# A change to a kernel

A Trainium2 kernel in raw Bass. Each change is traced through the code before it is run; then its result is given, and at the end why.

## The inputs

From the reference program:

~~~python
D_MODEL = 1024
BATCH = 1
SEQ = 1024
DEPTH = 2
ROPE_THETA = 10000.0
NORM_EPS = 1e-6
Q_BLOCK = 128
DIFF_HEADS = 4
DIFF_HEAD_DIM = 64
DIFF_QK_WIDTH = DIFF_HEADS * 2 * DIFF_HEAD_DIM
DIFF_WIDTH = DIFF_HEADS * 2 * DIFF_HEAD_DIM
DIFF_SUBLN_EPS = 1e-5
MLA_HEADS = 4
MLA_NOPE_DIM = 64
MLA_ROPE_DIM = 32
MLA_V_DIM = 64
MLA_Q_RANK = 256
MLA_KV_RANK = 128
MLA_WIDTH = MLA_HEADS * MLA_V_DIM
RET_HEADS = 4
RET_QK_DIM = 64
RET_V_DIM = 64
RET_CHUNK = 128
RET_QK_WIDTH = RET_HEADS * RET_QK_DIM
RET_WIDTH = RET_HEADS * RET_V_DIM
RET_GN_EPS = 1e-6
MIX_WIDTH = DIFF_WIDTH + MLA_WIDTH + RET_WIDTH
IN_SIZES = (DIFF_QK_WIDTH, DIFF_QK_WIDTH, DIFF_WIDTH,
            MLA_Q_RANK, MLA_KV_RANK, MLA_ROPE_DIM,
            RET_QK_WIDTH, RET_QK_WIDTH, RET_WIDTH, RET_WIDTH)
IN_COLS = sum(IN_SIZES)
FFN_HIDDEN = -(-8 * D_MODEL // (3 * 256)) * 256
kernel_name = "hybrid_diff_mla_retention_block"
_drawn_inputs = setup_inputs
def setup_inputs(seed: int = 0) -> dict:
    key = jax.random.key(seed)
    ks = jax.random.split(key, 24)
    f32 = jnp.float32
    L = DEPTH
    def dense(k, shape, fan_in):
        return jax.random.normal(k, shape, f32) * (fan_in ** -0.5)
    def gain(k, shape):
        return 1.0 + 0.01 * jax.random.normal(k, shape, f32)
    x = jax.random.normal(ks[0], (BATCH, SEQ, D_MODEL), f32)
    positions = (jnp.arange(SEQ, dtype=jnp.int32)[None, :]
                 + jax.random.randint(ks[1], (BATCH, 1), 0, 1024, dtype=jnp.int32))
    return {
        "x": x,
        "positions": positions,
        "attn_norm": gain(ks[2], (L, D_MODEL)),
        "w_in": dense(ks[3], (L, D_MODEL, IN_COLS), D_MODEL),
        "diff_lam_q1": 0.1 * jax.random.normal(ks[4], (L, DIFF_HEAD_DIM), f32),
        "diff_lam_k1": 0.1 * jax.random.normal(ks[5], (L, DIFF_HEAD_DIM), f32),
        "diff_lam_q2": 0.1 * jax.random.normal(ks[6], (L, DIFF_HEAD_DIM), f32),
        "diff_lam_k2": 0.1 * jax.random.normal(ks[7], (L, DIFF_HEAD_DIM), f32),
        "diff_subln": gain(ks[8], (L, 2 * DIFF_HEAD_DIM)),
        "mla_q_norm": gain(ks[9], (L, MLA_Q_RANK)),
        "mla_w_uq": dense(ks[10], (L, MLA_Q_RANK, MLA_HEADS * (MLA_NOPE_DIM + MLA_ROPE_DIM)), MLA_Q_RANK),
        "mla_kv_norm": gain(ks[11], (L, MLA_KV_RANK)),
        "mla_w_ukv": dense(ks[12], (L, MLA_KV_RANK, MLA_HEADS * (MLA_NOPE_DIM + MLA_V_DIM)), MLA_KV_RANK),
        "ret_gn_w": gain(ks[13], (L, RET_WIDTH)),
        "ret_gn_b": 0.01 * jax.random.normal(ks[14], (L, RET_WIDTH), f32),
        "w_out": dense(ks[15], (L, MIX_WIDTH, D_MODEL), MIX_WIDTH),
        "ffn_norm": gain(ks[16], (L, D_MODEL)),
        "w_gate": dense(ks[17], (L, D_MODEL, FFN_HIDDEN), D_MODEL),
        "w_up": dense(ks[18], (L, D_MODEL, FFN_HIDDEN), D_MODEL),
        "w_down": dense(ks[19], (L, FFN_HIDDEN, D_MODEL), FFN_HIDDEN),
        "final_norm": gain(ks[20], (D_MODEL,)),
    }
def setup_inputs(seed=0):
    import zlib
    import numpy as np
    out = dict(_drawn_inputs(seed))
    spreads = {}
    factors = {'attn_norm': 3.706,
     'diff_subln': 7.842,
     'mla_q_norm': 8.0,
     'mla_kv_norm': 8.0,
     'ret_gn_w': 8.0,
     'ret_gn_b': 8.0,
     'ffn_norm': 6.233,
     'final_norm': 5.914}
    for name, (base, spread) in spreads.items():
        noise = np.random.default_rng([zlib.crc32(name.encode()), seed]).standard_normal(out[name].shape)
        drawn = base * np.exp(spread * noise) if base else spread * noise
        out[name] = jnp.asarray(drawn.astype(out[name].dtype))
    for name, factor in factors.items():
        out[name] = (out[name] * factor).astype(out[name].dtype)
    return out
~~~

## The kernel

This version passes the check below. Parts that the changes do not touch are left out, as marked.

~~~python
import math
from contextlib import ExitStack
import numpy as np
import concourse.bass as bass
from concourse import mybir
F32 = mybir.dt.float32
F32R = mybir.dt.float32r
I32 = mybir.dt.int32
ALU = mybir.AluOpType
ACT = mybir.ActivationFunctionType
AX_X = mybir.AxisListType.X
P = 128
# ... lines 13 to 15 left out
T = SEQ // P
KD = D // P
DESC = range(T - 1, -1, -1)
DIFF_HEADS, DIFF_DIM = 4, 64
MLA_HEADS, NOPE, ROPE, MLA_V = 4, 64, 32, 64
MLA_QK = NOPE + ROPE
Q_RANK, KV_RANK = 256, 128
RET_HEADS, RET_DIM = 4, 64
RET_PAIRS = RET_HEADS // 2
# ... lines 25 to 29 left out
RET_W = RET_HEADS * RET_DIM
# ... lines 31 to 33 left out
COL_RET = COL_MLA + MLA_COLS
# ... lines 35 to 40 left out
CH_DIFF, CH_MLA, CH_UKV, CH_RET, CH_OUT, CHUNKS = 0, 4, 5, 6, 8, 10
Z_MLA, Z_RET, Z_UNITS = 4 * T, 5 * T, 7 * T
ROPE_RET = 4 * T
ATT_UNITS = DIFF_HEADS * T + MLA_HEADS * T
def groups_of_four(t):
    return (t + 4) // 4
PT_RINGS = sum(groups_of_four(t) for t in range(T))
RING = 2 * KD + 4 * (T + PT_RINGS) + (T + 4 * (T + PT_RINGS)) + 2 * T + 2 * 2 * KD
PARTS = 4
# ... lines 50 to 54 left out
def diff_rings():
    ring, after = 2 * KD, {}
    for a in DIFF_STEPS:
# ... lines 58 to 63 left out
        for u in diff_transposes(a)[len(early):]:
            ring += 1
            after[u] = ring
# ... lines 67 to 73 stand in the diff
    s_exp=2 * DIFF_HEADS * T + MLA_HEADS * T,
    inv_sum=ATT_UNITS, lam_ratio=DIFF_HEADS * T, p_ready=DIFF_HEADS * T, pv_done=ATT_UNITS, o_free=ATT_UNITS,
    o_sq=DIFF_HEADS * T, o_ms=3 * DIFF_HEADS * T, o_rr=DIFF_HEADS * T, o_out=ATT_UNITS,
# ... lines 77 to 83 stand in the diff
    fg_in0=32 * GROUPS, fg_in1=32 * GROUPS, fd_in=16 * GROUPS, f_hi=3 * GROUPS, f_lo=3 * GROUPS,
    gu_done=4 * GROUPS, f_silu=4 * GROUPS, f_mul=4 * GROUPS, f_ahi=4 * GROUPS, f_act=4 * GROUPS,
# ... lines 86 to 112 left out
def hybrid_block_kernel(nc, x, positions, attn_norm, w_in, diff_lam_q1, diff_lam_k1, diff_lam_q2, diff_lam_k2,
# ... lines 114 to 121 left out
    KB = 1024
    HT, WSLOT, XREG, EREG, MREG, CREG = 0, 64 * KB, 128 * KB, 160 * KB, 176 * KB, 200 * KB
    def sb(name, shape, dt, at):
        return nc.alloc_sbuf_tensor_at(name, shape, dt, offset=base + at)
    ht_hi = sb("ht_hi", [P, KD, SEQ], F32R, HT)
    ht_lo = sb("ht_lo", [P, KD, SEQ], F32R, HT + 32 * KB)
    def weight(name, shape, at):
        size = 4 * int(np.prod(shape[1:]))
        return (sb(name + "_hi", shape, F32R, at), sb(name + "_lo", shape, F32R, at + size),
                sb(name + "_raw", shape, F32, at + size))
    slots = [WSLOT, WSLOT + 32 * KB]
    w_diff = [weight(f"w_diff{i}", [P, KD, 3 * P], slots[i]) for i in range(2)]
# ... lines 134 to 140 stand in the diff
    X = sb("X", [P, T, D], F32, XREG)
    mixed_rows = sb("mixed_rows", [P, T, D], F32, XREG)
# ... lines 143 to 150 left out
    m_v = sb("m_v", [P, T, MLA_HEADS, 2, MLA_V], F32R, XREG + 16 * KB)
# ... lines 152 to 155 left out
    mpt_hi = [pt_hi, sb("mpt_hi1", [P, T, P], F32R, slots[1])]
    mpt_lo = [pt_lo, sb("mpt_lo1", [P, T, P], F32R, slots[1] + 4 * KB)]
    rope_a = [sb(f"rope_a{i}", [P, 4, 2, 32], F32, MREG + (8 + i) * KB) for i in range(2)]
    rope_b = [sb(f"rope_b{i}", [P, 4, 2, 32], F32, MREG + (10 + i) * KB) for i in range(2)]
# ... lines 160 to 166 stand in the diff
    cn = sb("cn", [P, 3, P], F32, EREG)
    ct_hi = sb("ct_hi", [P, 3, P], F32R, EREG + 1536)
# ... lines 169 to 176 left out
    gn_b = sb("gn_b", [P, RET_W], F32, EREG + 3 * KB)
    rt_hi = [sb(f"rt_hi{i}", [P, 3, P], F32R, EREG + 4 * KB + 1536 * i) for i in range(2)]
# ... lines 179 to 199 stand in the diff
    act_lo = sb("act_lo", [P, GM, SEQ], F32R, EREG + 8 * KB)
    f_gate = [sb(f"f_gate{i}", [P, 512], F32, MREG + 2 * i * KB) for i in range(2)]
# ... lines 202 to 231 left out
    xz = small(2, 4)
    cd = small(2)
    lam_const = small(2)
    m_mx = [keep(f"m_mx{i}", [P, MLA_V]) for i in range(2)]
# ... lines 236 to 247 left out
    inv_sum = small(4, 2)
# ... lines 249 to 256 left out
    bn = small(2, 2, 6)
# ... lines 258 to 266 left out
    with ctx:
        ctx.enter_context(nc.allow_non_contiguous_dma(reason="columns of gains and positions, a few KB"))
        banks = ctx.enter_context(nc.psum_tensor("banks", [P, 8, 512], F32))
        S = {name: ctx.enter_context(nc.semaphore(name)) for name in PER}
# ... lines 271 to 273 left out
        SCORE = [banks[:, 0:2, :].rearrange("p b n -> p (b n)"), banks[:, 2:4, :].rearrange("p b n -> p (b n)")]
        Z_BANK, O_BANK = 4, 7
# ... lines 276 to 279 left out
        RET_INNER, RET_STATE, RET_OUT = (0, 1), 7, (2, 3)
        def tokens(t, n=1):
            return slice(t * P, (t + n) * P)
        def tile_of(unit):
            return T - 1 - unit % T
        DIFF_UNITS = DIFF_HEADS * T
        qk_ring = diff_rings()
# ... lines 287 to 294 stand in the diff
            sp.dma_start(consts[:], const_dram).then_inc(S["const_in"], 16)
            sp.dma_start(ident[:], const_dram[:, C_IDENT:C_IDENT + P]).then_inc(S["const_in"], 16)
            sp.dma_start(xz[:], const_dram[:, C_XZ:C_XZ + 8]).then_inc(S["const_in"], 16)
# ... lines 298 to 302 left out
            with sp.Fori(0, DEPTH) as L:
# ... lines 304 to 311 left out
                def load_columns(chunk, w, starts, width):
# ... lines 313 to 323 stand in the diff
                sp.wait_ge(S["gu_done"], L * PER["gu_done"] + GU_CREDIT)
                load_diff(0)
                sp.wait_ge(S["fd_done"], L * PER["fd_done"] + D_CREDIT)
# ... lines 327 to 352 left out
                sp.wait_ge(S["z_done"], L * PER["z_done"] + Z_MLA + T)
                load_ret(0)
                for h in range(MLA_HEADS):
# ... lines 356 to 372 stand in the diff
                    arrives(X[:, 4 * half:4 * half + 4, :], x_dram.rearrange("(t p) d -> p t d", p=P)[:, 4 * half:4 * half + 4, :],
# ... lines 374 to 399 left out
        def _(pe):
# ... lines 401 to 404 left out
            def products(bank, pairs, first=True, last=True):
                mm = None
                for i, (lhsT, rhs) in enumerate(pairs):
                    mm = pe.matmul(bank, lhsT, rhs, start=first and i == 0, stop=last and i == len(pairs) - 1)
                return mm
            def split(a, b):
                return [(a[0], b[0]), (a[0], b[1]), (a[1], b[0])]
            with pe.Fori(0, DEPTH) as L:
# ... lines 413 to 432 left out
                def project(u, t, chunk, w, n, parts=(0, 1)):
                    if 0 in parts:
                        pe.wait_ge(S["w_hi"], L * PER["w_hi"] + PARTS * (chunk + 1))
                        pe.wait_ge(S["w_lo"], L * PER["w_lo"] + chunk + 1)
                        if u == Z_MLA:
                            pe.wait_ge(S["o_free"], L * PER["o_free"] + DIFF_UNITS)
                        if T < u <= Z_MLA or u >= Z_MLA + T:
                            pe.wait_ge(S["z_free"], L * PER["z_free"] + u)
                        elif u >= 2:
                            pe.wait_ge(S["z_free"], L * PER["z_free"] + u - 1)
                    bank = banks[:, z_bank(u), 0:n]
                    for part in parts:
                        pairs = [pair for k in range(part * KD // 2, (part + 1) * KD // 2) for pair in
                                 split((ht_hi[:, k, tokens(t)], ht_lo[:, k, tokens(t)]), (w[0][:, k, :], w[1][:, k, :]))]
                        mm = products(bank, pairs, first=part == 0, last=part == 1)
                    if 1 in parts:
                        mm.then_inc(S["z_done"], 1)
# ... lines 450 to 477 left out
                def weighted(bank, hi, lo, v, width):
                    for kb, v_kb in enumerate(v):
                        pe.matmul(bank[:, 0:2 * width], hi[:, kb, :], v_kb.rearrange("p c d -> p (c d)"), start=kb == 0, stop=False)
                        mm = pe.matmul(bank[:, 0:width], lo[:, kb, :], v_kb[:, 0, :], start=False, stop=kb == len(v) - 1)
                    mm.then_inc(S["pv_done"], 1)
# ... lines 483 to 566 left out
                def mla_probs(a):
                    if 0 <= a < MLA_UNITS:
                        pe.wait_ge(S["s_exp"], L * PER["s_exp"] + 2 * DIFF_UNITS + a + 1)
                        transpose_probs(mexpo[a % 2], tile_of(a))
                        mp_ring[a] = ring[0]
                def mla_output(a):
# ... lines 573 to 583 stand in the diff
                    if u >= 1:
# ... lines 585 to 587 left out
                    if u >= 1:
# ... lines 589 to 600 stand in the diff
                def ret_transpose(p, t):
                    n = p * T + t
                    pe.wait_ge(S["r_xz"], L * PER["r_xz"] + n + 1)
# ... lines 604 to 610 left out
                def ret_inner(p, t):
# ... lines 612 to 615 left out
                    hi, lo = rt_hi[n % 2], rt_lo[n % 2]
                    for j in range(2):
                        at_ = slice(64 * j, 64 * j + 64)
                        mm = products(banks[:, RET_INNER[j], 0:P], split((hi[at_, 1, :], lo[at_, 1, :]), (hi[at_, 0, :], lo[at_, 0, :])))
                    mm.then_inc(S["ri_done"], 1)
                    if t < T - 1:
# ... lines 622 to 661 stand in the diff
                ring_empty()
# ... lines 663 to 669 stand in the diff
                    for t in range(T):
# ... lines 671 to 673 left out
                        pairs = [pair for k in range(KD) for pair in
# ... lines 675 to 710 left out
        def _(act):
# ... lines 712 to 718 left out
            with act.Fori(0, DEPTH) as L:
                ring = [0]
                def round_ring():
                    ring[0] += 1
# ... lines 723 to 729 stand in the diff
                    act.wait_ge(S[ready], L * PER[ready] + n)
# ... lines 731 to 734 left out
                def high_rows(gain):
                    for half in range(2):
                        for k in range(KD):
                            r = round_ring()
                            act.activation(ht_hi[:, k, tokens(4 * half, 4)], banks[:, NORM_BANKS[r % 4], :], ACT.Copy,
                                           scale=gain[:, k:k + 1] if gain is not None else 1.0).then_inc(S["tr_hi"], 1)
                def weights(chunk, parts=range(PARTS)):
                    if chunk < CH_MLA:
                        w, n = w_diff[chunk % 2], 3 * (chunk // 2 + 1)
                    elif chunk == CH_MLA:
                        w, n = w_mla, 7
                    elif chunk == CH_UKV:
# ... lines 747 to 755 stand in the diff
                weights(0)
# ... lines 757 to 863 left out
                for a in MLA_STEPS:
                    if 0 <= a - 1 < MLA_UNITS:
                        high_probs(DIFF_UNITS + a - 1, tile_of(a - 1), mpt_hi[(a - 1) % 2], 1)
                    if a + T < MLA_UNITS:
# ... lines 868 to 885 stand in the diff
                        act.wait_ge(S["ri_done"], L * PER["ri_done"] + n - 1)
# ... lines 887 to 898 left out
                def ret_inner(n):
# ... lines 900 to 902 left out
                    act.activation(r_at_hi[:], r_at[:], ACT.Copy).then_inc(S["r_athi"], 1)
# ... lines 904 to 910 stand in the diff
                    if 1 <= n <= RET_UNITS:
                        ret_high_k(n - 1)
# ... lines 913 to 922 stand in the diff
                    act.wait_ge(S[f"fg_in{m}"], L * PER[f"fg_in{m}"] + 32)
                    act.activation(w_gu[m][0][:], w_gu[m][2][:], ACT.Copy).then_inc(S["f_hi"], 1)
# ... lines 925 to 948 left out
        def _(dve):
# ... lines 950 to 975 left out
            with dve.Fori(0, DEPTH) as L:
# ... lines 977 to 1017 left out
                def rotate(z, a, b, t):
                    dve.tensor_tensor(a[:].rearrange("p v s d -> p (v s) d"), z.rearrange("p (v d) -> p v d", d=32),
                                      cos_d[:, t, :].unsqueeze(1).to_broadcast([P, 8, 32]), ALU.mult)
                    return dve.tensor_tensor(b[:], z.rearrange("p (v s d) -> p v s d", v=4, s=2)[:, :, ::-1, :],
                                             sin_d[:, t].unsqueeze(1).to_broadcast([P, 4, 2, 32]), ALU.mult)
# ... lines 1023 to 1029 left out
                    rotate(bank[:, 0:2 * P], rope_a[u % 2], rope_b[u % 2], tile_of(u)).then_inc(S["rope_ab"], 1)
# ... lines 1031 to 1072 left out
                def take_output(dst, bank, width):
                    dve.tensor_reduce(dst, bank[:, 0:2 * width].rearrange("p (c d) -> p d c", c=2), AX_X, ALU.add).then_inc(S["o_free"], 1)
# ... lines 1075 to 1133 left out
                def mla_sum(a):
                    if 0 <= a < MLA_UNITS:
                        dve.wait_ge(S["s_exp"], L * PER["s_exp"] + 2 * DIFF_UNITS + a + 1)
                        if a >= 4:
                            dve.wait_ge(S["o_out"], L * PER["o_out"] + DIFF_UNITS + a - 3)
                        dve.reciprocal(inv_sum[:, a % 4, 0:1], exp_sum[:, a % 2, 0:1]).then_inc(S["inv_sum"], 1)
                def mla_take(a):
# ... lines 1141 to 1147 stand in the diff
                    if u < T:
                        mla_latents(u)
# ... lines 1150 to 1155 stand in the diff
                        low_probs(tile_of(a - 1), mpt_hi[(a - 1) % 2], mpt_lo[(a - 1) % 2])
                    if a + T < MLA_UNITS:
# ... lines 1158 to 1174 stand in the diff
                    r = low_ring()
                    dve.tensor_tensor(rt_lo[n % 2][:].rearrange("p b n -> p (b n)"), banks[:, TR_BANKS[r % 2], 0:3 * P],
                                      rt_hi[n % 2][:].rearrange("p b n -> p (b n)").bitcast(F32), ALU.subtract).then_inc(S["tr_free"], 1)
                def ret_inner(n):
# ... lines 1179 to 1184 left out
                    dve.tensor_tensor(r_at[:].rearrange("p (j n) -> p j n", j=2), banks[:, 0:2, 0:P], decay[:, p, :].rearrange("p (j n) -> p j n", j=2), ALU.mult).then_inc(S["r_at"], 1)
                    if n % T < T - 1:
# ... lines 1187 to 1191 left out
                        if n % T == 0:
                            st = dve.tensor_copy(r_st[:], banks[:, RET_STATE, 0:P])
                        else:
                            st = dve.scalar_tensor_tensor(r_st[:], r_st[:], cd[:, p:p + 1], banks[:, RET_STATE, 0:P], ALU.mult, ALU.add)
                        st.then_inc(S["r_st"], 1)
# ... lines 1197 to 1204 stand in the diff
                    for j in range(2):
                        st = dve.bn_aggr(mv[:, b, j, :], bn[:, b, j, :])
                    st.then_inc(S["r_mv"], 1)
                def ret_normed(n):
                    b = n % 2
                    dve.wait_ge(S["r_rstd"], L * PER["r_rstd"] + n + 1)
# ... lines 1211 to 1217 stand in the diff
                    if 2 <= n < RET_UNITS + 2:
                        ret_inner(n - 2)
# ... lines 1220 to 1265 left out
        def _(pool):
# ... lines 1267 to 1270 left out
            with pool.Fori(0, DEPTH) as L:
# ... lines 1272 to 1282 left out
                def weights(chunk, parts=range(PARTS)):
                    if chunk == CH_UKV:
                        pool.wait_ge(S["w_hi"], L * PER["w_hi"] + PARTS * (chunk + 1))
                        pool.tensor_tensor(w_uq[1][:], w_uq[2][:], w_uq[0][:].bitcast(F32), ALU.subtract)
# ... lines 1287 to 1293 stand in the diff
                        k = slice(i * step, (i + 1) * step)
                        st = pool.tensor_tensor(w[1][:, k, :], w[2][:, k, :], w[0][:, k, :].bitcast(F32), ALU.subtract)
                        if i == PARTS - 1:
                            st.then_inc(S["w_lo"], 1)
                weights(0)
                inverse_roots(0)
                def rotation(n, a, b, dst, copies):
                    pool.wait_ge(S["rope_ab"], L * PER["rope_ab"] + n + 1)
                    a, b = (x[:].rearrange("p v s d -> p v (s d)").unsqueeze(2).to_broadcast([P, 4, copies, 64]) for x in (a, b))
                    return pool.tensor_tensor(dst[:] if copies > 1 else dst[:].unsqueeze(2), a, b, ALU.add)
# ... lines 1304 to 1325 left out
                    pool.tensor_tensor(d_mx[a % 2][:], d_mx[a % 2][:], subln[:], ALU.mult).then_inc(S["o_out"], 1)
# ... lines 1327 to 1336 left out
                        pool.tensor_scalar(w_ukv[2][:], w_ukv[2][:], kv_gain[:], None, ALU.mult).then_inc(S["w_gain"], 1)
# ... lines 1338 to 1361 left out
                for s in range(T + 1):
                    if s < T:
                        mla_roots(T - 1 - s)
                    if s >= 1:
                        mla_q_rotation(T - s)
                for a in range(MLA_UNITS):
                    pool.wait_ge(S["inv_sum"], L * PER["inv_sum"] + DIFF_UNITS + a + 1)
                    pool.wait_ge(S[f"mix_out{a % 2}"], L * PER[f"mix_out{a % 2}"] + 16 * ((DIFF_UNITS + a) // 2))
# ... lines 1370 to 1390 stand in the diff
                    pool.tensor_tensor(rk_lo[b][:], r_xzt[b][:, 2:4, :].rearrange("p a d -> p (a d)"), rk_hi[b][:].bitcast(F32), ALU.subtract)\
                        .then_inc(S["r_kzlo"], 1)
                def ret_inner(n):
                    pool.wait_ge(S["r_athi"], L * PER["r_athi"] + n + 1)
                    pool.tensor_tensor(r_at_lo[:], r_at[:], r_at_hi[:].bitcast(F32), ALU.subtract).then_inc(S["r_atlo"], 1)
                    if n % T < T - 1:
# ... lines 1397 to 1403 stand in the diff
                    pool.sem_inc(S["passed"], 1)
                    pool.tensor_scalar(r_ms[:, b, :], mv[:, b, :, 1], GN_EPS, None, ALU.add).then_inc(S["r_ms"], 1)
                    pool.wait_ge(S["r_ms"], L * PER["r_ms"] + n + 1)
                    inverse_root(r_rs[:, b, :], r_ms[:, b, :]).then_inc(S["r_rstd"], 1)
                def ret_finish(n):
# ... lines 1409 to 1415 left out
                    pool.tensor_tensor(r_mx[b][:], r_mx[b][:], gn_b[:, cols], ALU.add).then_inc(S["r_gb"], 1)
# ... lines 1417 to 1423 stand in the diff
                    if 1 <= n <= RET_UNITS:
# ... lines 1425 to 1438 stand in the diff
                    pool.tensor_tensor(w_gu[m][1][:], w_gu[m][2][:], w_gu[m][0][:].bitcast(F32), ALU.subtract).then_inc(S["f_lo"], 1)
# ... lines 1440 to 1456 left out
def kernel(**inputs):
# ... lines 1458 to 1463 left out
    for name in _INS:
        a = _np.ascontiguousarray(inputs[name])
        arrays[f"in_{name}_dram"] = a
        args.append(nc.dram_tensor(f"in_{name}_dram", a.shape, _mybir.dt.from_np(a.dtype), kind="ExternalInput").ap())
# ... lines 1468 to 1474 left out
~~~

## The check

Each version is built for the chip and then run in the instruction-level simulator with its race detector on. The run must end, and the outputs must be finite and agree with the reference within bounds. A version can fail by a data race, a semaphore race, a deadlock, NaN or inf, wrong values, a read of memory that it has not written, or a refusal by the build. The simulator fills memory that was never written with NaN and refuses most reads of bytes that still belong to an earlier tile.

## Change 1, to the kernel above

~~~diff
--- before.py
+++ after.py
@@ -67,7 +67,7 @@
     return after
 PER = dict(
     params_in=16 * 8, ret_in=16 * 3, x_saved=16, x_back0=16, x_back1=16, mix_in=16,
-    w_in0=16 * (3 + 3 + 1 + 4 + 1), w_in1=16 * (3 + 3 + 4 + 4 + 1), w_gain=1, w_hi=PARTS * CHUNKS, w_lo=CHUNKS,
+    w_in0=16 * (3 + 3 + 1 + 4 + 4 + 1), w_in1=16 * (3 + 3 + 4 + 1), w_gain=1, w_hi=PARTS * CHUNKS, w_lo=CHUNKS,
     lam=5, n_sq=2 * T, n_ms=4, n_rstd=4, n_xn=2 * T, tr_done=RING, tr_hi=RING, tr_free=RING,
     z_done=Z_UNITS, z_free=Z_UNITS, rope_ab=6 * T, rope_sum=6 * T, v_hi=6 * T,
     s_done=2 * DIFF_HEADS * T + MLA_HEADS * T, s_max=2 * DIFF_HEADS * T + MLA_HEADS * T,
@@ -77,7 +77,7 @@
     mix_out0=8 * ATT_UNITS, mix_out1=8 * ATT_UNITS,
     m_sq=T, m_sq2=T, m_ms=2 * T, m_rstd=T, m_kab=T, m_krope=T, u_done=T, m_nope=T, m_vhi=T, m_qab=T, u_free=T,
     m_qrope=T,
-    r_xz=2 * T, r_kzhi=2 * T, r_kzlo=2 * T, ri_done=2 * T, r_at=2 * T, r_athi=2 * T, r_atlo=2 * T,
+    r_vlo=2 * T, r_take=2 * T, r_xz=2 * T, r_kzhi=2 * T, r_kzlo=2 * T, ri_done=2 * T, r_at=2 * T, r_athi=2 * T, r_atlo=2 * T,
     ro_done=2 * T, rs_done=2 * (T - 1), r_st=2 * (T - 1), r_sthi=2 * (T - 1), r_stlo=2 * (T - 1),
     r_bn=2 * T, r_mv=2 * T, r_ms=2 * T, r_rstd=2 * T, r_on=2 * T, r_gw=2 * T, r_gb=2 * T, r_mx=2 * T,
     out_done=2 * T, out_add=2 * T,
@@ -134,7 +134,7 @@
     w_mla = weight("w_mla", [P, KD, MLA_COLS], slots[0])
     w_uq = weight("w_uq", [P, Q_RANK // P, MLA_HEADS * MLA_QK], slots[1])
     w_ukv = weight("w_ukv", [P, MLA_HEADS * (NOPE + MLA_V)], slots[1] + 8 * KB)
-    w_ret = [weight(f"w_ret{i}", [P, KD, 4 * P], slots[i]) for i in range(2)]
+    w_ret = weight("w_ret", [P, KD, 4 * P], slots[0])
     w_o = [weight(f"w_o{i}", [P, KD, 512], slots[i]) for i in range(2)]
     w_gu = [weight(f"w_gu{m}", [P, 2, KD, P], slots[0] + 16 * KB * m) for m in range(2)]
     w_dn = weight("w_dn", [P, GM, D], slots[1])
@@ -160,7 +160,7 @@
     qk_rot = [sb(f"qk_rot{i}", [P, 4, 2, 64], F32, MREG + (12 + 2 * i) * KB) for i in range(2)]
     d_mx = [sb(f"d_mx{i}", [P, P], F32, MREG + 16 * KB + 512 * i) for i in range(2)]
     d_sum = [sb(f"d_sum{i}", [P, P], F32, MREG + 22 * KB + 512 * i) for i in range(2)]
-    m_sum = [sb(f"m_sum{i}", [P, MLA_V], F32, slots[1] + 16 * KB + 256 * i) for i in range(2)]
+    m_sum = [sb(f"m_sum{i}", [P, MLA_V], F32, slots[1] + 8 * KB + 256 * i) for i in range(2)]
     square_out = sb("square_out", [P, P], F32, MREG + 17 * KB)
     m_q = sb("m_q", [P, T, MLA_HEADS, MLA_QK], F32, MREG)
     m_k = sb("m_k", [P, T, MLA_HEADS, MLA_QK], F32, MREG + 12 * KB)
@@ -179,21 +179,22 @@
     rt_lo = [sb(f"rt_lo{i}", [P, 3, P], F32R, EREG + 7 * KB + 1536 * i) for i in range(2)]
     rk_hi = [sb(f"rk_hi{i}", [P, P], F32R, EREG + 10 * KB + 512 * i) for i in range(2)]
     rk_lo = [sb(f"rk_lo{i}", [P, P], F32R, EREG + 11 * KB + 512 * i) for i in range(2)]
-    rv_hi = [sb(f"rv_hi{i}", [P, P], F32R, EREG + 12 * KB + 512 * i) for i in range(3)]
-    rv_lo = [sb(f"rv_lo{i}", [P, P], F32R, EREG + 12 * KB + 1536 + 512 * i) for i in range(3)]
-    r_ab = [(sb(f"r_a{i}", [P, 4, 2, 32], F32, MREG + 2 * i * KB),
-             sb(f"r_b{i}", [P, 4, 2, 32], F32, MREG + (2 * i + 1) * KB)) for i in range(2)]
-    r_rot = [sb(f"r_rot{i}", [P, 4, 64], F32, MREG + (4 + i) * KB) for i in range(2)]
-    r_xzt = [sb(f"r_xzt{i}", [P, 4, 64], F32, MREG + (6 + i) * KB) for i in range(2)]
-    r_at = sb("r_at", [P, 2 * P], F32, MREG + 8 * KB)
-    r_at_hi = sb("r_at_hi", [P, 2 * P], F32R, MREG + 9 * KB)
-    r_at_lo = sb("r_at_lo", [P, 2 * P], F32R, MREG + 10 * KB)
-    r_st = sb("r_st", [P, P], F32, MREG + 11 * KB)
-    r_st_hi = [sb(f"r_st_hi{i}", [P, P], F32R, MREG + 12 * KB + 512 * i) for i in range(2)]
-    r_st_lo = [sb(f"r_st_lo{i}", [P, P], F32R, MREG + 13 * KB + 512 * i) for i in range(2)]
-    r_gate = [sb(f"r_gate{i}", [P, P], F32, MREG + 14 * KB + 512 * i) for i in range(3)]
-    r_norm = [sb(f"r_norm{i}", [P, P], F32, MREG + 16 * KB + 512 * i) for i in range(2)]
-    r_mx = [sb(f"r_mx{i}", [P, P], F32, MREG + 17 * KB + 512 * i) for i in range(2)]
+    rv = [sb(f"rv{i}", [P, 2, 2, RET_DIM], F32R, EREG + (12 + i) * KB) for i in range(3)]
+    r_z = [sb(f"r_z{n}", [P, 4 * P], F32, slots[1] + (16 + 2 * n) * KB if n < T else
+              slots[1] + (10 + 2 * (n - T)) * KB if n < T + 3 else MREG + 2 * (n - T - 3) * KB) for n in range(2 * T)]
+    r_ab = [(sb(f"r_a{i}", [P, 4, 2, 32], F32, HT + 2 * i * KB),
+             sb(f"r_b{i}", [P, 4, 2, 32], F32, HT + (2 * i + 1) * KB)) for i in range(2)]
+    r_rot = [sb(f"r_rot{i}", [P, 4, 64], F32, HT + (4 + i) * KB) for i in range(2)]
+    r_xzt = [sb(f"r_xzt{i}", [P, 4, 64], F32, HT + (6 + i) * KB) for i in range(2)]
+    r_at = sb("r_at", [P, 2 * P], F32, MREG + 10 * KB)
+    r_at_hi = sb("r_at_hi", [P, 2 * P], F32R, MREG + 11 * KB)
+    r_at_lo = sb("r_at_lo", [P, 2 * P], F32R, MREG + 12 * KB)
+    r_st = sb("r_st", [P, P], F32, MREG + 13 * KB)
+    r_sum = [sb(f"r_sum{i}", [P, 2, RET_DIM], F32, MREG + 13 * KB + 512 + 512 * i) for i in range(2)]
+    r_st2 = [sb(f"r_st2{i}", [P, 2, P], F32R, MREG + (15 + i) * KB) for i in range(2)]
+    r_gate = [sb(f"r_gate{i}", [P, P], F32, MREG + 17 * KB + 512 * i) for i in range(3)]
+    r_norm = [sb(f"r_norm{i}", [P, P], F32, MREG + 19 * KB + 512 * i) for i in range(2)]
+    r_mx = [sb(f"r_mx{i}", [P, P], F32, MREG + 20 * KB + 512 * i) for i in range(2)]
     rows, rows1 = sb("rows", [P, 4, D], F32, MREG), sb("rows1", [P, 4, D], F32, EREG)
     row_square = sb("row_square", [P, D], F32, MREG + 16 * KB)
     act_hi = sb("act_hi", [P, GM, SEQ], F32R, EREG)
@@ -287,8 +288,10 @@
         MLA_UNITS = MLA_HEADS * T
         MLA_STEPS = range(-T, MLA_UNITS + 3)
         RET_UNITS = RET_PAIRS * T
-        def o_bank(a):
-            return (Z_BANK, O_BANK)[a % 2]
+        ret_unit_at = {(5 if n < T else 13) + n: n for n in range(RET_UNITS)}
+        ROUND_RET = (0, 17)
+        def slot(chunk):
+            return 0 if chunk == CH_RET + 1 else chunk % 2
         block = ctx.enter_context(nc.Block())
         @block.sync
         def _(sp):
@@ -313,11 +316,11 @@
                     src = w_in[L].rearrange("(k p) n -> p k n", p=P)
                     for i, start in enumerate(starts):
                         arrives(w[:, :, i * width:(i + 1) * width], src[:, :, start:start + width],
-                                f"w_in{chunk % 2}")
+                                f"w_in{slot(chunk)}")
                 def load_diff(h):
                     load_columns(h, w_diff[h % 2][2], [c + h * P for c in (COL_DQ, COL_DK, COL_DV)], P)
                 def load_ret(p):
-                    load_columns(CH_RET + p, w_ret[p][2], [COL_RET + i * RET_W + p * P for i in range(4)], P)
+                    load_columns(CH_RET + p, w_ret[2], [COL_RET + i * RET_W + p * P for i in range(4)], P)
                 def load_out(c):
                     arrives(w_o[c][2][:], w_out[L].rearrange("(k p) n -> p k n", p=P)[:, :, c * 512:(c + 1) * 512],
                             f"w_in{c}")
@@ -356,17 +359,23 @@
                     for t in DESC:
                         a = DIFF_HEADS * T + h * T + (T - 1 - t)
                         store_mixed("o_out", a + 1, t, MIX_MLA + h * MLA_V, MLA_V, m_mx[a % 2][:], a)
+                        if h * T + T - 1 - t == 9:
+                            sp.wait_ge(S["z_done"], L * PER["z_done"] + Z_RET + T)
+                            load_ret(1)
+                        if h * T + T - 1 - t == 25:
+                            sp.wait_ge(S["z_done"], L * PER["z_done"] + Z_UNITS)
+                            load_out(0)
                 sp.wait_ge(S["pv_done"], L * PER["pv_done"] + ATT_UNITS)
-                load_ret(1)
                 arrives(decay[:], decay_dram.rearrange("p (a n) -> p a n", a=RET_PAIRS), "ret_in")
                 arrives(gn_w[:], ret_gn_w[L].partition_broadcast(P), "ret_in")
                 arrives(gn_b[:], ret_gn_b[L].partition_broadcast(P), "ret_in")
                 sp.wait_ge(S["mix_out0"], L * PER["mix_out0"] + PER["mix_out0"])
                 sp.wait_ge(S["mix_out1"], L * PER["mix_out1"] + PER["mix_out1"])
                 arrives(mixed_rows[:, :, 0:MIX_RET], mixed_dram.rearrange("(t p) d -> p t d", p=P)[:, :, 0:MIX_RET], "mix_in")
-                for p in range(RET_PAIRS):
-                    sp.wait_ge(S["z_done"], L * PER["z_done"] + Z_RET + (p + 1) * T)
-                    load_out(p)
+                sp.wait_ge(S["v_hi"], L * PER["v_hi"] + ROPE_RET + T + 3)
+                sp.wait_ge(S["r_vlo"], L * PER["r_vlo"] + T + 3)
+                sp.wait_ge(S["rope_ab"], L * PER["rope_ab"] + ROPE_RET + T + 3)
+                load_out(1)
                 sp.wait_ge(S["x_saved"], L * PER["x_saved"] + 16)
                 for half in range(2):
                     sp.wait_ge(S["tr_done"], L * PER["tr_done"] + RING - 2 * 2 * KD + (half + 1) * KD)
@@ -573,11 +582,11 @@
                     if not 0 <= a < MLA_UNITS:
                         return
                     h, t = a // T, tile_of(a)
-                    pe.wait_ge(S["o_free"], L * PER["o_free"] + DIFF_UNITS + a - 1)
+                    pe.wait_ge(S["o_free"], L * PER["o_free"] + DIFF_UNITS + a)
                     if mp_ring[a] > freed[0]:
                         pe.wait_ge(S["tr_free"], L * PER["tr_free"] + mp_ring[a])
                         freed[0] = mp_ring[a]
-                    weighted(banks[:, o_bank(a), :], mpt_hi[a % 2], mpt_lo[a % 2], [m_v[:, kb, h] for kb in range(t + 1)], MLA_V)
+                    weighted(banks[:, O_BANK, :], mpt_hi[a % 2], mpt_lo[a % 2], [m_v[:, kb, h] for kb in range(t + 1)], MLA_V)
                 for u in range(T + 1):
                     if u < T:
                         mla_latents(u, 0)
@@ -589,12 +598,18 @@
                         mla_up(u - 1)
                 pe.wait_ge(S["u_free"], L * PER["u_free"] + T)
                 pe.wait_ge(S["m_nope"], L * PER["m_nope"] + T)
+                def ret_project(a, part):
+                    if a in ret_unit_at:
+                        n = ret_unit_at[a]
+                        project(Z_RET + n, n % T, CH_RET + n // T, w_ret, 4 * P, (part,))
                 for a in MLA_STEPS:
                     if 0 <= a < MLA_UNITS and a % T:
                         mla_scores(a)
+                    ret_project(a, 0)
                     mla_probs(a - 1)
                     if a + T < MLA_UNITS:
                         mla_transpose(a + T)
+                    ret_project(a, 1)
                     mla_output(a - 2)
                     if 0 <= a < MLA_UNITS and a % T == 0:
                         mla_scores(a)
@@ -622,40 +637,37 @@
                         n_s = p * (T - 1) + t
                         pe.wait_ge(S["r_kzhi"], L * PER["r_kzhi"] + n + 1)
                         pe.wait_ge(S["r_kzlo"], L * PER["r_kzlo"] + n + 1)
-                        pe.wait_ge(S["z_free"], L * PER["z_free"] + Z_RET + n + 1)
+                        pe.wait_ge(S["r_vlo"], L * PER["r_vlo"] + n + 1)
                         if n_s >= 1:
                             pe.wait_ge(S["r_st"], L * PER["r_st"] + n_s)
-                        products(banks[:, RET_STATE, 0:P], split((rk_hi[n % 2][:], rk_lo[n % 2][:]), (rv_hi[n % 3][:], rv_lo[n % 3][:])))\
+                        products(banks[:, RET_STATE, 0:P], split((rk_hi[n % 2][:], rk_lo[n % 2][:]), (rv[n % 3][:, :, 0, :], rv[n % 3][:, :, 1, :])))\
                             .then_inc(S["rs_done"], 1)
                 def ret_output(p, t):
                     n = p * T + t
                     pe.wait_ge(S["r_athi"], L * PER["r_athi"] + n + 1)
                     pe.wait_ge(S["r_atlo"], L * PER["r_atlo"] + n + 1)
-                    pe.wait_ge(S["z_free"], L * PER["z_free"] + Z_RET + n + 1)
+                    pe.wait_ge(S["r_vlo"], L * PER["r_vlo"] + n + 1)
                     if n >= 1:
-                        pe.wait_ge(S["r_on"], L * PER["r_on"] + n)
+                        pe.wait_ge(S["r_take"], L * PER["r_take"] + n)
                     if t >= 1:
                         pe.wait_ge(S["r_sthi"], L * PER["r_sthi"] + p * (T - 1) + t)
                         pe.wait_ge(S["r_stlo"], L * PER["r_stlo"] + p * (T - 1) + t)
                     for j in range(2):
                         at_ = slice(64 * j, 64 * j + 64)
-                        pairs = split((r_at_hi[:, tokens(j)], r_at_lo[:, tokens(j)]), (rv_hi[n % 3][:, at_], rv_lo[n % 3][:, at_]))
+                        operands = [(r_at_hi[:, tokens(j)], r_at_lo[:, tokens(j)], rv[n % 3][:, j])]
                         if t >= 1:
-                            pairs += split((rt_hi[n % 2][at_, 2, :], rt_lo[n % 2][at_, 2, :]),
-                                           (r_st_hi[(t - 1) % 2][at_, at_], r_st_lo[(t - 1) % 2][at_, at_]))
-                        mm = products(banks[:, RET_OUT[j], 0:64], pairs)
+                            operands.append((rt_hi[n % 2][at_, 2, :], rt_lo[n % 2][at_, 2, :], r_st2[(t - 1) % 2][at_, :, at_]))
+                        for i, (hi, lo, sides) in enumerate(operands):
+                            pe.matmul(banks[:, RET_OUT[j], 0:P].rearrange("p (c d) -> p c d", c=2), hi, sides, start=i == 0, stop=False)
+                            mm = pe.matmul(banks[:, RET_OUT[j], 0:64], lo, sides[:, 0, :], start=False, stop=i == len(operands) - 1)
                     mm.then_inc(S["ro_done"], 1)
                 pe.wait_ge(S["s_exp"], L * PER["s_exp"] + PER["s_exp"])
                 pe.wait_ge(S["o_free"], L * PER["o_free"] + PER["o_free"])
-                for n in range(RET_UNITS + 2):
+                for n in range(1, RET_UNITS + 2):
                     if n >= 2:
                         ret_inner((n - 2) // T, (n - 2) % T)
-                    if n < RET_UNITS:
-                        project(Z_RET + n, n % T, CH_RET + n // T, w_ret[n // T], 512, (0,))
-                    if 1 <= n <= RET_UNITS:
+                    if n <= RET_UNITS:
                         ret_transpose((n - 1) // T, (n - 1) % T)
-                    if n < RET_UNITS:
-                        project(Z_RET + n, n % T, CH_RET + n // T, w_ret[n // T], 512, (1,))
                     if n >= 2:
                         ret_output((n - 2) // T, (n - 2) % T)
                 pe.wait_ge(S["z_free"], L * PER["z_free"] + Z_UNITS)
@@ -663,7 +675,7 @@
                 transpose_rows((mixed_rows[:, 0:4, :], mixed_rows[:, 4:8, :]),
                                ([("mix_in", 16), ("r_mx", T + 4)], [("r_mx", 2 * T)]))
                 ring_empty()
-                pe.wait_ge(S["r_on"], L * PER["r_on"] + 2 * T)
+                pe.wait_ge(S["r_take"], L * PER["r_take"] + 2 * T)
                 for c in range(2):
                     pe.wait_ge(S["w_hi"], L * PER["w_hi"] + CH_OUT + c + 1)
                     pe.wait_ge(S["w_lo"], L * PER["w_lo"] + CH_OUT + c + 1)
@@ -723,7 +735,7 @@
                     act.wait_ge(S["tr_done"], L * PER["tr_done"] + ring[0])
                     return ring[0] - 1
                 def round_weights(chunk, n_in, parts, whole=PARTS):
-                    act.wait_ge(S[f"w_in{chunk % 2}"], L * PER[f"w_in{chunk % 2}"] + n_in)
+                    act.wait_ge(S[f"w_in{slot(chunk)}"], L * PER[f"w_in{slot(chunk)}"] + n_in)
                     for hi, raw in parts:
                         act.activation(hi, raw, ACT.Copy).then_inc(S["w_hi"], PARTS // whole)
                 def square_rows(norm, t, ready, n):
@@ -747,9 +759,9 @@
                         act.wait_ge(S["w_gain"], L * PER["w_gain"] + 1)
                         return round_weights(chunk, 16 * 10, [(w_uq[0][:], w_uq[2][:]), (w_ukv[0][:], w_ukv[2][:])], 2)
                     elif chunk < CH_OUT:
-                        w, n = w_ret[chunk % 2], (11, 14)[chunk % 2]
+                        w, n = w_ret, (11, 15)[chunk % 2]
                     else:
-                        w, n = w_o[chunk % 2], (12, 15)[chunk % 2]
+                        w, n = w_o[chunk % 2], (16, 11)[chunk % 2]
                     step = KD // PARTS
                     round_weights(chunk, 16 * n, [(w[0][:, i * step:(i + 1) * step, :], w[2][:, i * step:(i + 1) * step, :])
                                                   for i in parts])
@@ -868,18 +880,31 @@
                         mla_qk(a + T)
                     if 0 <= a < MLA_UNITS:
                         exponentials(2 * DIFF_UNITS + a, mexpo[a % 2][:, 0:(tile_of(a) + 1) * P], a, 0, tile_of(a))
-                    if T <= a < T + PARTS:
-                        weights(CH_RET, [a - T])
+                    if a in ret_unit_at:
+                        n = ret_unit_at[a]
+                        act.wait_ge(S["z_done"], L * PER["z_done"] + Z_RET + n + 1)
+                        act.activation(r_z[n][:], banks[:, Z_BANK, :], ACT.Copy).then_inc(S["z_free"], 1)
+                    for p in range(RET_PAIRS):
+                        if 0 <= a - ROUND_RET[p] < PARTS:
+                            weights(CH_RET + p, [a - ROUND_RET[p]])
                 def ret_gate_and_v(n):
-                    act.wait_ge(S["z_done"], L * PER["z_done"] + Z_RET + n + 1)
-                    bank = banks[:, Z_BANK, :]
-                    if n == 0:
-                        act.wait_ge(S["pv_done"], L * PER["pv_done"] + ATT_UNITS)
                     if n >= 3:
                         act.wait_ge(S["r_mx"], L * PER["r_mx"] + n - 2)
                         act.wait_ge(S["ro_done"], L * PER["ro_done"] + n - 2)
-                    act.activation(r_gate[n % 3][:], bank[:, 3 * P:4 * P], ACT.Silu)
-                    act.activation(rv_hi[n % 3][:], bank[:, 2 * P:3 * P], ACT.Copy).then_inc(S["v_hi"], 1)
+                    if n == 0:
+                        act.wait_ge(S["pv_done"], L * PER["pv_done"] + ATT_UNITS)
+                        act.wait_ge(S["z_free"], L * PER["z_free"] + Z_UNITS)
+                    act.activation(rv[n % 3][:, :, 0, :], r_z[n][:, 2 * P:3 * P].rearrange("p (j d) -> p j d", j=2), ACT.Copy).then_inc(S["v_hi"], 1)
+                    act.activation(r_gate[n % 3][:], r_z[n][:, 3 * P:4 * P], ACT.Silu)
+                def ret_scaled(n):
+                    act.wait_ge(S["rope_sum"], L * PER["rope_sum"] + ROPE_RET + n + 1)
+                    if n >= 2:
+                        act.wait_ge(S["tr_done"], L * PER["tr_done"] + ret_ring + n - 1)
+                        act.wait_ge(S["r_kzlo"], L * PER["r_kzlo"] + n - 1)
+                    for i in range(4):
+                        st = act.activation(r_xzt[n % 2][:, i, :], r_rot[n % 2][:, i, :], ACT.Copy, scale=xz[:, n // T, i:i + 1])
+                    st.then_inc(S["r_xz"], 1)
+                ret_ring = RING - 2 * 2 * KD - 2 * T
                 def ret_high_k(n):
                     act.wait_ge(S["r_xz"], L * PER["r_xz"] + n + 1)
                     if n >= 2:
@@ -904,7 +929,7 @@
                     if n % T < T - 1:
                         i = rs_count(n)
                         act.wait_ge(S["r_st"], L * PER["r_st"] + i + 1)
-                        act.activation(r_st_hi[n % T % 2][:], r_st[:], ACT.Copy).then_inc(S["r_sthi"], 1)
+                        act.activation(r_st2[n % T % 2][:, 0, :], r_st[:], ACT.Copy).then_inc(S["r_sthi"], 1)
                 for n in range(RET_UNITS + 2):
                     if n >= 2:
                         ret_inner(n - 2)
@@ -913,10 +938,9 @@
                         ret_high(n - 1)
                     if n < RET_UNITS:
                         ret_gate_and_v(n)
+                        ret_scaled(n)
                     if 2 <= n < 2 + PARTS:
-                        weights(CH_RET + 1, [n - 2])
-                    if T + 2 <= n < T + 2 + PARTS:
-                        weights(CH_OUT, [n - T - 2])
+                        weights(CH_OUT, [n - 2])
                 weights(CH_OUT + 1)
                 high_rows(None)
                 for m in range(GM):
@@ -1141,7 +1165,7 @@
                     if 0 <= a < MLA_UNITS:
                         dve.wait_ge(S["pv_done"], L * PER["pv_done"] + DIFF_UNITS + a + 1)
                         dve.wait_ge(S["o_out"], L * PER["o_out"] + DIFF_UNITS + a - 1)
-                        take_output(m_sum[a % 2][:], banks[:, o_bank(a), :], MLA_V)
+                        take_output(m_sum[a % 2][:], banks[:, O_BANK, :], MLA_V)
                 for u in range(T + 1):
                     if u >= 1:
                         mla_low_latents()
@@ -1150,6 +1174,7 @@
                     if u >= 1:
                         mla_up(u - 1)
                 for a in MLA_STEPS:
+                    mla_take(a - 3)
                     if 0 <= a < MLA_UNITS and a % T:
                         negated_max(2 * DIFF_UNITS + a, a, 0, tile_of(a))
                     if 0 <= a - 1 < MLA_UNITS:
@@ -1158,17 +1183,22 @@
                         mla_low(a + T)
                     if 0 <= a < MLA_UNITS and a % T == 0:
                         negated_max(2 * DIFF_UNITS + a, a, 0, tile_of(a))
-                    mla_take(a - 3)
                     mla_sum(a - 1)
                 def ret_rotate(n):
-                    t = n % T
-                    dve.wait_ge(S["v_hi"], L * PER["v_hi"] + ROPE_RET + n + 1)
-                    bank = banks[:, Z_BANK, :]
+                    if n == 0:
+                        dve.wait_ge(S["z_free"], L * PER["z_free"] + Z_UNITS)
                     if n >= 2:
                         dve.wait_ge(S["rope_sum"], L * PER["rope_sum"] + ROPE_RET + n - 1)
-                    rotate(bank[:, 0:2 * P], r_ab[n % 2][0], r_ab[n % 2][1], t).then_inc(S["rope_ab"], 1)
-                    dve.tensor_tensor(rv_lo[n % 3][:], bank[:, 2 * P:3 * P], rv_hi[n % 3][:].bitcast(F32), ALU.subtract)\
-                        .then_inc(S["z_free"], 1)
+                    rotate(r_z[n][:, 0:2 * P], r_ab[n % 2][0], r_ab[n % 2][1], n % T).then_inc(S["rope_ab"], 1)
+                    dve.wait_ge(S["v_hi"], L * PER["v_hi"] + ROPE_RET + n + 1)
+                    dve.tensor_tensor(rv[n % 3][:, :, 1, :], r_z[n][:, 2 * P:3 * P].rearrange("p (j d) -> p j d", j=2),
+                                      rv[n % 3][:, :, 0, :].bitcast(F32), ALU.subtract).then_inc(S["r_vlo"], 1)
+                    if n >= 2:
+                        dve.wait_ge(S["tr_done"], L * PER["tr_done"] + ring[0])
+                        dve.wait_ge(S["r_xz"], L * PER["r_xz"] + n - 1)
+                    dve.wait_ge(S["rope_ab"], L * PER["rope_ab"] + ROPE_RET + n + 1)
+                    dve.tensor_tensor(r_rot[n % 2][:], r_ab[n % 2][0][:].rearrange("p v s d -> p v (s d)"),
+                                      r_ab[n % 2][1][:].rearrange("p v s d -> p v (s d)"), ALU.add).then_inc(S["rope_sum"], 1)
                 def rs_count(n):
                     return n - n // T
                 def ret_low(n):
@@ -1197,8 +1227,13 @@
                 def ret_moments(n):
                     b = n % 2
                     dve.wait_ge(S["ro_done"], L * PER["ro_done"] + n + 1)
+                    if n >= 2:
+                        dve.wait_ge(S["r_on"], L * PER["r_on"] + n - 1)
+                    dve.tensor_reduce(r_sum[b][:], banks[:, RET_OUT[0]:RET_OUT[1] + 1, 0:P].rearrange("p j (c d) -> p j d c", c=2),
+                                      AX_X, ALU.add).then_inc(S["r_take"], 1)
+                    dve.wait_ge(S["r_take"], L * PER["r_take"] + n + 1)
                     for j in range(2):
-                        st = dve.bn_stats(bn[:, b, j, :], banks[:, RET_OUT[j], 0:64])
+                        st = dve.bn_stats(bn[:, b, j, :], r_sum[b][:, j, :])
                     st.then_inc(S["r_bn"], 1)
                     dve.wait_ge(S["r_bn"], L * PER["r_bn"] + n + 1)
                     dve.sem_inc(S["passed"], 1)
@@ -1211,7 +1246,7 @@
                     if n >= 2:
                         dve.wait_ge(S["r_gw"], L * PER["r_gw"] + n - 1)
                     for j in range(2):
-                        st = dve.tensor_scalar(r_norm[b][:, 64 * j:64 * j + 64], banks[:, RET_OUT[j], 0:64],
+                        st = dve.tensor_scalar(r_norm[b][:, 64 * j:64 * j + 64], r_sum[b][:, j, :],
                                                mv[:, b, j, 0:1], r_rs[:, b, j:j + 1], ALU.subtract, ALU.mult)
                     st.then_inc(S["r_on"], 1)
                 for n in range(RET_UNITS + 3):
@@ -1287,7 +1322,7 @@
                         pool.tensor_tensor(w_ukv[1][:], w_ukv[2][:], w_ukv[0][:].bitcast(F32), ALU.subtract).then_inc(S["w_lo"], 1)
                         return
                     w = (w_diff[chunk % 2] if chunk < CH_MLA else w_mla if chunk == CH_MLA else
-                         w_ret[chunk % 2] if chunk < CH_OUT else w_o[chunk % 2])
+                         w_ret if chunk < CH_OUT else w_o[chunk % 2])
                     step = KD // PARTS
                     for i in parts:
                         pool.wait_ge(S["w_hi"], L * PER["w_hi"] + PARTS * chunk + i + 1)
@@ -1370,21 +1405,11 @@
                     pool.wait_ge(S["o_free"], L * PER["o_free"] + DIFF_UNITS + a + 1)
                     pool.tensor_tensor(m_mx[a % 2][:], m_sum[a % 2][:], inv_sum[:, a % 4, 0:1].to_broadcast([P, MLA_V]), ALU.mult)\
                         .then_inc(S["o_out"], 1)
-                    if T <= a < T + PARTS:
-                        weights(CH_RET, [a - T])
+                    for p in range(RET_PAIRS):
+                        if 0 <= a - ROUND_RET[p] < PARTS:
+                            weights(CH_RET + p, [a - ROUND_RET[p]])
                 def rs_count(n):
                     return n - n // T
-                def ret_scaled(n):
-                    b = n % 2
-                    if n == 0:
-                        pool.wait_ge(S["pv_done"], L * PER["pv_done"] + ATT_UNITS)
-                    if n >= 2:
-                        pool.wait_ge(S["tr_done"], L * PER["tr_done"] + ret_ring + n - 1)
-                        pool.wait_ge(S["r_kzhi"], L * PER["r_kzhi"] + n - 1)
-                    rotation(ROPE_RET + n, r_ab[b][0], r_ab[b][1], r_rot[b], 1).then_inc(S["rope_sum"], 1)
-                    pool.wait_ge(S["rope_sum"], L * PER["rope_sum"] + ROPE_RET + n + 1)
-                    pool.tensor_tensor(r_xzt[b][:], r_rot[b][:], xz[:, n // T, :].unsqueeze(2).to_broadcast([P, 4, 64]), ALU.mult)\
-                        .then_inc(S["r_xz"], 1)
                 def ret_low_k(n):
                     b = n % 2
                     pool.wait_ge(S["r_kzhi"], L * PER["r_kzhi"] + n + 1)
@@ -1397,7 +1422,7 @@
                         i = rs_count(n)
                         pool.wait_ge(S["r_sthi"], L * PER["r_sthi"] + i + 1)
                         b = n % T % 2
-                        pool.tensor_tensor(r_st_lo[b][:], r_st[:], r_st_hi[b][:].bitcast(F32), ALU.subtract).then_inc(S["r_stlo"], 1)
+                        pool.tensor_tensor(r_st2[b][:, 1, :], r_st[:], r_st2[b][:, 0, :].bitcast(F32), ALU.subtract).then_inc(S["r_stlo"], 1)
                 def ret_root(n):
                     b = n % 2
                     pool.wait_ge(S["r_mv"], L * PER["r_mv"] + n + 1)
@@ -1417,7 +1442,6 @@
                     pool.wait_ge(S["r_gb"], L * PER["r_gb"] + n + 1)
                     pool.tensor_tensor(mixed_rows[:, n % T, MIX_RET + p * P:MIX_RET + (p + 1) * P], r_mx[b][:], r_gate[n % 3][:], ALU.mult)\
                         .then_inc(S["r_mx"], 1)
-                ret_ring = RING - 2 * 2 * KD - 2 * T
                 for n in range(RET_UNITS + 3):
                     if 2 <= n < RET_UNITS + 2:
                         ret_inner(n - 2)
@@ -1425,14 +1449,10 @@
                         ret_low_k(n - 1)
                     if n >= 3:
                         ret_finish(n - 3)
-                    if n < RET_UNITS:
-                        ret_scaled(n)
                     if 2 <= n < RET_UNITS + 2:
                         ret_root(n - 2)
                     if 2 <= n < 2 + PARTS:
-                        weights(CH_RET + 1, [n - 2])
-                    if T + 2 <= n < T + 2 + PARTS:
-                        weights(CH_OUT, [n - T - 2])
+                        weights(CH_OUT, [n - 2])
                 weights(CH_OUT + 1)
                 for m in range(GM):
                     pool.wait_ge(S["f_hi"], L * PER["f_hi"] + m + 1)
~~~

### Trace

1. The diff, hunk by hunk.
- `PER`: `w_in0` becomes 16*16, `w_in1` 16*11; `r_vlo` and `r_take` are new, 2*T each.
- `w_ret` becomes one 32 KB buffer in `slots[0]`; `m_sum` moves to `slots[1]` + 8 KB.
- `rv`, `r_z`, `r_ab`, `r_rot`, `r_xzt`, `r_at*`, `r_sum`, `r_st2`, `r_gate`, `r_norm`, `r_mx` are laid out anew in EREG, `slots[1]`, MREG and HT.
- `o_bank` goes; `ret_unit_at`, `ROUND_RET = (0, 17)` and `slot` are new.
- SP: `load_ret(1)` at MLA unit 9, `load_out(0)` at unit 25, `load_out(1)` after new waits.
- PE: all MLA outputs use `O_BANK`; retention projections move into `MLA_STEPS`; state and output products use packed hi/lo operands.
- ACT: `slot(chunk)`, new counts, rounding at steps 0..3 and 17..20, evacuation into `r_z`, `ret_scaled`.
- DVE: `mla_take(a - 3)` moves to the front of the step; `ret_rotate` adds the sum; `r_sum` is reduced before the moments.
- Pool: weight lows at units 0..3 and 17..20; `ret_scaled` is removed.

2. Load counts. Slot 0 takes 3 + 3 + 1 = 7 loads, then 4 (11), 4 (15) and 1 (16). Slot 1 takes 3 + 3 + 4 = 10, then 1 (11). ACT waits `(11, 15)` and `(16, 11)`, and `slot(7)` is 0. The counts agree with `PER`.

3. Space. `r_z` holds 512 fp32, 2 KB each: n = 0..7 fill `slots[1]` 16..32 KB, n = 8..10 fill 10..16 KB, and n = 11..15 fill MREG 0..10 KB. `mpt_hi1` and `mpt_lo1` end at 8 KB, and `m_sum` ends at 8.5 KB. In MREG: `r_at*` 10..13, `r_st` 13..13.5, `r_sum` 13.5..14.5, `r_st2` 15..17, `r_gate` 17..18.5, `r_norm` 19..20, `r_mx` 20..21 KB. None of these overlap each other.

4. Does `r_z[11]` overwrite `m_q` (MREG 0..12 KB) too early? It is written at step 13 + 11 = 24. The last `mla_transpose(a + T)` has a = 23. ACT waits `z_done` of a projection that PE issues afterwards, and the Trainium skill's TensorE page says matmuls complete in program order. Closed by `act.wait_ge(S["z_done"], ... + Z_RET + n + 1)`.

5. Output bank. With one bank, `mla_output(a)` waits `o_free` >= DIFF_UNITS + a, so every earlier unit has been taken. DVE takes unit a - 3 at the start of step a, and PE outputs it at step a - 1. Taken alone this pipeline advances.

6. First retention projection, on PE. `ret_unit_at` has key 5 + 0 = 5 for n = 0. At step a = 5 PE issues, in order: `mla_scores(5)`, `ret_project(a, 0)`, `mla_probs(4)`, `mla_transpose(13)`, `ret_project(a, 1)`, `mla_output(a - 2)` = `mla_output(3)`. Part 0 of `project` runs with chunk `CH_RET` = 6:
- `pe.wait_ge(S["w_hi"], L * PER["w_hi"] + PARTS * (chunk + 1))`, that is 28;
- `pe.wait_ge(S["w_lo"], L * PER["w_lo"] + chunk + 1)`, that is 7.
ACT rounds chunk 6 at its steps 0..3, so `w_hi` reaches 28 without PE step 5: `exponentials(3)` needs scores that PE issues at step 3. The first wait closes.

7. Who raises `w_lo` to 7? Chunks 0..5 give one each, 6 in all, which fits `w_lo=CHUNKS`. The seventh comes from Pool's `weights(CH_RET, ...)` with `if i == PARTS - 1: st.then_inc(S["w_lo"], 1)`, so from part 3. Pool calls it under `if 0 <= a - ROUND_RET[p] < PARTS`, so part 3 falls in Pool's unit a = 3, at the end of the loop body.

8. Pool's unit 3 first meets `pool.wait_ge(S["o_free"], L * PER["o_free"] + DIFF_UNITS + a + 1)`, that is 32 + 4 = 36 in the first layer. The diff units give 32, and each `take_output` of the MLA gives 1, so unit 3 must have been taken. That take is in DVE's step 6: `mla_take(a - 3)` with `dve.wait_ge(S["pv_done"], ... + DIFF_UNITS + a + 1)` for unit 3, that is 36. `weighted` raises `pv_done` once per unit, so the 36th comes from `mla_output(3)`, which PE issues at step 5.

9. Could PE reach `mla_output(3)` before `ret_project(5, 0)`? Step 4 ends at `mla_output(2)`, so `pv_done` stands at 35 and `o_free` at most at 35. At step 5 the wait for `w_lo` >= 7 stands earlier in the same instruction stream than `mla_output(3)`. The TensorE page allows LDWEIGHTS to be pulled ahead of in-flight matmuls, but it keeps matmuls in program order, so nothing moves the output past the wait.
The cycle is: PE `project` waits for Pool's part 3; Pool waits for DVE's take of unit 3; DVE waits for `pv_done` of unit 3; PE would issue that only after `project`. No timing breaks it.

10. Might another path increment these semaphores? `o_free` and `pv_done` have `PER` = ATT_UNITS = 64, which is exactly 32 + 32, and `w_lo` has 10 for 10 chunks. No spare increment is left. Pool's loop from the `inv_sum` wait to `weights` is printed whole. PE's `MLA_STEPS` body is printed through the output call. The second pair has the same shape: n = 8 at step 21 needs `w_lo` 8 from Pool's unit 20, whose output comes at step 22.

11. Remaining places.
- `load_ret(1)` at SP unit 9 waits for n = 7, at PE step 12. By then Pool needs only earlier stores (unit 11 needs store 9), so this wait alone would close.
- `load_out(1)` writes the raw half, `slots[1]` 16..32 KB, that is `r_z[0..7]`. The Silu read of `r_z[n]` follows the `v_hi` increment, but the wait is for n = 10, and ACT has by then waited for `r_mx` of unit 7, whose gate that Silu wrote.
- HT reuse waits for `z_free` >= Z_UNITS in `ret_rotate(0)`.
- `rv[n % 3]` reuse waits for `ro_done` n - 2.
- The packed matmul writes 128 columns with start and then adds 64, within one bank, which fits the accumulation rule of the PSUM page.
- All of these except SP's step 9 wait lie after the stop at step 5.

12. Before the stop, is there an earlier fault? `m_sum` now lies over the `w_ukv` hi part (`slots[1]` + 8 KB). It is first written after `pv_done` of an MLA unit, which PE issues after `mla_up(T - 1)`. That closes. The chunk 6 rounding at steps 0..3 writes `slots[0]`; `load_ret(0)` follows `z_done` of all MLA latents. Whether a buffer in left-out lines also lies there cannot be seen, and it is not counted.

13. Weighing. The retention counts, layouts and reuse waits hold where they are printed. The cycle of steps 6 to 9 is certain on every schedule and is met in the first layer at MLA step 5. Forecast: the run stops there, with PE waiting on `w_lo`, Pool on `o_free` and DVE on `pv_done`.

Verdict before the run: it deadlocks (chance of passing: 4 in 100).

### Result

The version deadlocked.

~~~text
DeadlockException: Deadlock detected!
simulate(): machine quiescent with 7 timeline(s) still parked — deadlock:
  Core 0: PL waits for DVE, DVE waits for ACT, ACT waits for PE, PE waits for PL.
  The program has branches, so an instruction said to be still to come may never run.
  Core 0: PL is stuck at I-14454 (TensorTensor, kernel.py:1406): o_free (Sem131) is 35 and must be >= 36. DVE I-10328 (TensorReduce, kernel.py:1098) adds 1 on each pass of its loop, and DVE is stuck in that loop at I-11745; 63 more instructions would add to it.
  Core 0: DVE is stuck at I-11745 (TensorTensor, kernel.py:1089): tr_hi (Sem117) is 125 and must be >= 126. ACT I-7210 (Activation, kernel.py:751) adds 1 on each pass of its loop, and ACT is stuck in that loop at I-8720; 231 more instructions would add to it.
  Core 0: ACT is stuck at I-8720 (RegisterAlu, just before kernel.py:798): tr_done (Sem116) is 125 and must be >= 126. PE I-827 (Matmult, kernel.py:440) adds 1 on each pass of its loop, and PE is stuck in that loop at I-4084; 231 more instructions would add to it.
  Core 0: PE is stuck at I-4084 (EventSemaphore, just before kernel.py:417): w_lo (Sem110) is 6 and must be >= 7. PL I-13301 (TensorTensor, kernel.py:1330) adds 1 on each pass of its loop, and PL is stuck in that loop at I-14454; 9 more instructions would add to it.
  Core 0: SP is stuck at I-534 (DMACopy, kernel.py:308): o_out (Sem135) is 35 and must be >= 36. PL I-13430 (TensorTensor, kernel.py:1361) adds 1 on each pass of its loop, and PL is stuck in that loop at I-14454; 63 more instructions would add to it.
~~~

## Trying a fix

Steps 6 to 9 of the trace found it: PE's `w_lo` 6 of 7 and PL's `o_free` 35 of 36 are its numbers. ACT's and DVE's 125 of 126 follow PE's stop. Step 10's second pair needs two steps' delay, the first needs one.

~~~diff
--- before.py
+++ after.py
@@ -289,5 +289,5 @@
         MLA_STEPS = range(-T, MLA_UNITS + 3)
         RET_UNITS = RET_PAIRS * T
-        ret_unit_at = {(5 if n < T else 13) + n: n for n in range(RET_UNITS)}
+        ret_unit_at = {(6 if n < T else 15) + n: n for n in range(RET_UNITS)}
         ROUND_RET = (0, 17)
         def slot(chunk):
~~~

Projection n = 0 moves to step 6, after `mla_output(3)` at step 5; n = 8 moves to step 23, after `mla_output(20)` at step 22. The last projection is at step 30, inside `MLA_STEPS`. SP now holds at units 9 and 25 until PE steps 13 and 30; Pool may still run through units 11 and 27, which suffices. `r_z[11]` comes later than before. The retention phase has not yet run, and left-out waits there are the main risk. Chance of passing: 70 in 100.

The patched version passed the check.

The patched version ends and agrees with the reference; it was not run on a chip. The patch cures both pairs at PE: each projection now follows the output that lets Pool finish its chunk. It issues the first eight projections one step later and the rest two steps later, all still inside `MLA_STEPS`. By the code, Pool would serve too: `weights` ahead of its unit's waits, with `ROUND_RET[1]` at 16; that version was not run. No run tested the second delay alone.

## Why change 1 failed

An engine must not wait for work that another engine does only after an output which the first engine issues later in its own stream. Before the change the retention projections stood after the whole of `MLA_STEPS`, so every MLA output was issued before PE waited for a retention chunk. Unmet waits would stop a chip too (not run): by the code, no other increment exists.

The trace in hindsight. Steps 6 to 9 decided it. Step 9 places the DVE edge at `pv_done`: "DVE waits for `pv_done` of unit 3"; step 13 repeats it as "DVE on `pv_done`". DVE was parked earlier, on `tr_hi` 125 of 126, and reached PE through ACT's `tr_done`. The cycle through PE and Pool is unchanged. Step 11 is wrong to except SP's wait at unit 9 from what lies after the stop: SP was parked at the store of unit 3, on `o_out` 35 of 36, so it never reached that wait. The result confirms that chunks 0 to 5 give six `w_lo`. Step 10's second pair, PE step 21 against Pool unit 20, is a real cycle by the printed code, not reached in the failing run; the patched version removes it too. Step 12 left buffers in omitted lines uncounted.

To carry over. When work is moved into a software-pipelined loop, compare the step at which its consumer waits with the producer engine's own lag in that loop: a producer iteration gated on unit a must not, behind that gate, feed a wait that the consumer meets before issuing unit a.
